# A change to a kernel

A Trainium2 kernel in raw Bass. Each change is traced through the code before it is run; then its result is given, and at the end why.

## The inputs

From the reference program:

~~~python
D_MODEL = 1024
BATCH = 1
SEQ = 1024
DEPTH = 1
CHUNK = 64
Q_BLOCK = 128
PLE_DIM = 256
D_FF = 4 * D_MODEL
EPS = 1e-6
GLA_HEADS = 4
GLA_DK = D_MODEL // 16
GLA_DV = D_MODEL // 8
GLA_GATE_RANK = 16
GLA_TAU = 16.0
GLA_WIDTH = GLA_HEADS * GLA_DV
MLA_HEADS = 8
MLA_NOPE = 64
MLA_ROPE = 32
MLA_V = 64
MLA_QK = MLA_NOPE + MLA_ROPE
MLA_Q_RANK = 256
MLA_KV_RANK = 128
MLA_WIDTH = MLA_HEADS * MLA_V
ROPE_THETA = 10000.0
D_MIX = GLA_WIDTH + MLA_WIDTH
IN_SPLITS = (GLA_HEADS * GLA_DK, GLA_HEADS * GLA_DK, GLA_WIDTH, GLA_GATE_RANK,
             GLA_WIDTH, MLA_Q_RANK, MLA_KV_RANK, MLA_ROPE)
D_IN = (GLA_HEADS * GLA_DK * 2 + GLA_WIDTH * 2 + GLA_GATE_RANK
        + MLA_Q_RANK + MLA_KV_RANK + MLA_ROPE)
POOL_WINDOWS = (2, 4, 8, 16)
N_POOL_GROUPS = len(POOL_WINDOWS)
POOL_WIDTH = D_MODEL // 2
POOL_GC = POOL_WIDTH // N_POOL_GROUPS
HEAD_DIM = 64
N_Q_HEADS = (D_MODEL // 2) // HEAD_DIM
N_KV_HEADS = 2
GROUP = N_Q_HEADS // N_KV_HEADS
WINDOW = 128
BLOCK = 128
def setup_inputs(seed=0):
    out = dict(first_inputs(seed))
    for name, value in second_inputs(seed + 1).items():
        if name != "x":
            out[name + "_2"] = value
    return out
def setup_inputs(seed=0):
    import zlib
    import numpy as np
    out = dict(_drawn_inputs(seed))
    spreads = {}
    factors = {'gla_gate_b': 2.89,
     'mla_q_norm': 6.879,
     'mla_kv_norm': 3.632,
     'qk_norm_q': 6.492,
     'qk_norm_k': 6.408,
     'ple_norm': 14.731,
     'b_ple_gate': 14.937,
     'b_in_2': 4.556,
     'attn_sinks_2': 8.0,
     'gla_gate_w2': 3.274,
     'gla_out_norm': 3.25}
    for name, (base, spread) in spreads.items():
        noise = np.random.default_rng([zlib.crc32(name.encode()), seed]).standard_normal(out[name].shape)
        drawn = base * np.exp(spread * noise) if base else spread * noise
        out[name] = __import__('jax').numpy.asarray(drawn.astype(out[name].dtype))
    for name, factor in factors.items():
        out[name] = (out[name] * factor).astype(out[name].dtype)
    return out
~~~

## The kernel

This version passes the check below. Parts that the changes do not touch are left out, as marked.

~~~python
import math
from contextlib import ExitStack
import concourse.bass as bass
import numpy as np
from concourse import mybir
F32 = mybir.dt.float32
F32R = mybir.dt.float32r
I32 = mybir.dt.int32
ACT = mybir.ActivationFunctionType
ALU = mybir.AluOpType
AX_X = mybir.AxisListType.X
P = 128
S = 1024
D = 1024
DT = D // P
# ... lines 16 to 36 left out
def build(nc, t):
    ctx = ExitStack()
    with ctx:
# ... lines 40 to 43 left out
        def sem(name):
            return ctx.enter_context(nc.semaphore(name))
        XB, PB, QB_, WB, TB, RB, CB = 0, 32, 96, 160, 184, 192, 204
# ... lines 47 to 50 left out
        w_hi, w_lo = at("w_hi", [P, 2, 1024], WB + 8, F32R), at("w_lo", [P, 2, 1024], WB + 16, F32R)
        T = at("T", [P, 2, S], TB)
        R = at("R", [P, S], RB)
        ssq = at("ssq", [P, S], RB + 4)
        sqs = at("sqs", [P, S], RB + 8)
        ones = at("ones", [P, P], CB)
        ident = at("ident", [P, P], CB + 0.5)
        col = at("col", [P, NCOL], CB + 1)
        small = at("small", [P, 64], CB + 1.5)
        eps_c, one_c, halfpi_c = small[:, 0:1], small[:, 1:2], small[:, 2:3]
        p_hi, p_lo = at("p_hi", [P, 2, S], QB_, F32R), at("p_lo", [P, 2, S], QB_ + 8, F32R)
        p_f = at("p_f", [P, 2, S], QB_ + 16)
        ppout = at("ppout", [P, DT, S], QB_ + 32)
        Z = at("Z", [P, 16, S], QB_)
        VT = at("VT", [P, WIN, 512], XB)
        Bc, E = at("Bc", [P, 2, S], XB + 16), at("E", [P, 2, S], XB + 24)
        EX = [at("EX1", [P, 2, S], PB + 56), E]
        KE = [at("KE0", [P, 2, S], TB), at("KE1", [P, 2, S], QB_ + 32)]
        QE = [at("QE0", [P, 2, WIN, 2, CHUNK], QB_ + 40), at("QE1", [P, 2, WIN, 2, CHUNK], PB + 48)]
        reset = at("reset", [P, S], RB + 4)
        gw2 = at("gw2", [P, 256], RB + 8)
        dmask = at("dmask", [P, P], RB + 9)
        lmask = at("lmask", [P, len(LEVELS), CHUNK], RB + 9.5, I32)
        SC = at("SC", [P, 2, 2, WIN, P], PB)
        ST8 = at("ST8", [P, 2, NCH, P], PB + 16)
        KDT = at("KDT", [P, WIN, 256], PB + 32)
        QX = at("QX", [P, 2, S], PB + 40)
        SQG = at("SQG", [P, 2, S], PB + 48)
        decay = small[:, 8:40]
        head_root = [KE[h // 2][:, h % 2, :] for h in range(GH)]
        head_gate = [E[:, 0, :], E[:, 1, :], Bc[:, 0, :], Bc[:, 1, :]]
        LSQ = at("LSQ", [P, 3, S], XB)
        LRT = at("LRT", [P, 2, S], XB + 16)
        QK = at("QK", [P, 2, 2, S], XB)
        SQ = at("SQ", [P, 2, S], XB + 16)
        SW = at("SW", [P, 2, S], XB + 24)
        RR = at("RR", [P, 2, S], PB)
        CT, SN = at("CT", [P, S], PB + 8), at("SN", [P, S], PB + 12)
        PT = at("PT", [P, 4, HALF], PB + 32)
        VA = at("VA", [P, 2, WIN, P], PB + 40)
        wq_h = at("wq_h", [P, 2, 192], RB)
        wk_h = at("wk_h", [P, 2, 64], RB + 1.5)
        wv_m = at("wv_m", [P, 512], RB + 2)
        freq = small[:, 52:53]
        mrow = at("mrow", [P, P], RB + 11)
        pos_i = at("pos_i", [P, S], XB + 28, I32)
        ang, kf, ki = at("ang", [P, S], PB + 56), at("kf", [P, S], PB + 60), at("ki", [P, S], XB + 24, I32)
        mx8 = small[:, 40:48]
        mxb = small[:, 48:52]
        Z2 = at("Z2", [P, 10, S], QB_)
        tabC, tabS = at("tabC", [P, S], QB_ + 40), at("tabS", [P, S], QB_ + 44)
        swq = at("swq", [P, 4, S], XB + 16)
        swk = at("swk", [P, S], QB_ + 48)
        kpad = at("kpad", [P, P + S], QB_ + 52)
        vpad = at("vpad", [P, WIN + 1, P], QB_ + 56.5)
        S2 = at("S2", [P, NQ, 256], QB_)
        P2 = at("P2", [P, NQ, 256], QB_ + 8)
        PT2 = at("PT2", [P, NQ, 2, P], QB_ + 40)
        DG = at("DG", [P, NQ, P], TB + 4)
        kb2 = at("kb2", [P, 2, 256], QB_ + 48)
        vb2 = at("vb2", [P, 2, 2, P], QB_ + 61)
        mask2 = at("mask2", [P, 2, 256], TB)
        qb2 = at("qb2", [P, 2, 4, P], RB + 8)
        wpool = at("wpool", [P, 4, P], RB + 4)
        icnt = at("icnt", [P, 4, 16], CB + 1.75)
        m8, e8, d8, r8 = (small[:, 48 + 0:56], small[:, 56:64], small[:, 8:16], small[:, 16:24])
        nm8 = small[:, 24:32]
        Xre = at("Xre", [P, DT, S], PB + 32)
        ps = ctx.enter_context(nc.psum_tensor("ps", [P, 8, HALF], F32))
        def banks(a, n):
            return ps[:, a:a + n, :].rearrange("p a b -> p (a b)")
        w_landed = [sem("w_landed0"), sem("w_landed1")]
        w_hi_done, w_lo_done = sem("w_hi_done"), sem("w_lo_done")
        mm_done, evac_done = sem("mm_done"), sem("evac_done")
        operand_hi, operand_ready = sem("operand_hi"), sem("operand_ready")
        sq_done, ssq_done, stat_done, r_done = sem("sq_done"), sem("ssq_done"), sem("stat_done"), sem("r_done")
        x_landed = [sem(f"x_landed{k}") for k in range(DT)]
        x_back = [sem("x_back0"), sem("x_back1")]
        p_landed, cst_landed, ones_set = sem("p_landed"), sem("cst_landed"), sem("ones_set")
        pp_mm, pp_evac, pp_spilled = sem("pp_mm"), sem("pp_evac"), sem("pp_spilled")
        act_step, dve_step, pool_step = sem("act_step"), sem("dve_step"), sem("pool_step")
        relu_sq = sem("relu_sq")
        pp_back, gated, pp_used, x_upd = sem("pp_back"), sem("gated"), sem("pp_used"), sem("x_upd")
        y_stored = sem("y_stored")
        g = {n: sem("gla_" + n) for n in (
            "consts", "w2", "zero", "logit", "lin", "soft", "cum", "exps", "kdec", "ln", "tr", "trc", "upd", "states",
            "lexp", "lq", "lk", "lmm", "lcp", "out", "oraw", "sq", "nst", "rn", "sig", "gated", "normed", "fin")}
        m = {n: sem("mla_" + n) for n in (
            "w0", "w1", "wv", "misc", "consts", "stat", "r", "lat", "angle", "sin", "job", "jev", "sq", "rr", "nrm",
            "swap", "swn", "rope", "scores", "corner", "red", "mx", "st", "exp", "pv", "inv", "ofree", "krot", "ln")}
        s = {n: sem("swa_" + n) for n in (
            "consts", "z", "pool", "ptmp", "pmm", "y", "vtr", "vtc", "zero", "swap", "rope", "swn", "blk", "vb", "qk", "sc", "mx",
            "exp", "den", "tra", "tca", "pv", "on", "otr", "otc", "spill", "sig", "mrg", "mt", "sqsum", "scaled")}
        fin, normed_out, x2_spilled = [sem("fin0"), sem("fin1")], sem("normed_out"), sem("x2_spilled")
        def bc(ap, shape):
            return ap.to_broadcast(shape)
        class Link:
            def __init__(self, eng, steps):
                self.eng, self.steps, self.n = eng, steps, 0
            def __call__(self, ins):
                ins.then_inc(self.steps, 1)
                self.n += 1
                self.eng.wait_ge(self.steps, self.n)
        def tile(ap, n):
            return ap[:, n, :] if isinstance(n, int) else ap[:, bass.ds(n, 1), :].rearrange("p a b -> p (a b)")
        def stream(eng, b0, n, body, n0=0, begun=0):
            with eng.Fori(begun, n // 2) as i:
                for j in range(2):
                    body(i * 2 + (b0 + j), i + b0 // 2, i * 2 + (n0 + j), j)
        def started(step):
            def body(b, turn, n, slot):
                return step(b, turn, n, slot, split_next=False)
            return body
        def normed(eng, b0, n, step, n0=0):
            started(step)(b0, b0 // 2, n0, 0)
            step(b0 + 1, b0 // 2, n0 + 1, 1)
            if n > 2:
                stream(eng, b0, n, step, n0, 1)
        block = ctx.enter_context(nc.Block())
        @block.sync
        def _(sp):
            def load(b, turn, n, slot):
                if not (isinstance(b, int) and b < 2):
                    sp.wait_ge(w_lo_done, b - 1)
                sp.dma_start(w_stage[:, slot, :], t["w_stream"][bass.ds(b * P, P), :]).then_inc(w_landed[slot], 16)
            load(0, 0, 0, 0)
            load(1, 0, 1, 1)
            stream(sp, 2, B_WOUT, load)
            sp.wait_ge(evac_done, B_WOUT)
            def head_weights(h, slot):
                if not isinstance(h, int) or h >= 2:
                    sp.wait_ge(m["job"], h * 12 - 20)
                sp.dma_start(wq_h[:, slot, :], t["w_uq"][bass.ds(h * P, P), :]).then_inc(m[f"w{slot}"], 16)
                sp.dma_start(wk_h[:, slot, :], t["w_uk"][bass.ds(h * P, P), :]).then_inc(m[f"w{slot}"], 16)
            def swap(h, slot):
                sp.wait_ge(m["nrm"], h * 2 + 2)
                if not isinstance(h, int) or h >= 1:
                    sp.wait_ge(m["rope"], h)
                sp.dma_start(SW[64:80, :, :], QK[80:96, slot, :, :]).then_inc(m["swap"], 16)
                sp.dma_start(SW[80:96, :, :], QK[64:80, slot, :, :]).then_inc(m["swap"], 16)
            head_weights(0, 0)
            head_weights(1, 1)
            swap(0, 0)
            with sp.Fori(0, MH // 2 - 1) as i:
                head_weights(i * 2 + 2, 0)
                swap(i * 2 + 1, 1)
                head_weights(i * 2 + 3, 1)
                swap(i * 2 + 2, 0)
            swap(MH - 1, 1)
            sp.wait_ge(m["st"], 12 * MH + 1)
            def residual(k, turn, slot):
                if not isinstance(k, int):
                    sp.wait_ge(x_back[slot], turn * 16)
                sp.dma_start(tile(X, k), t["xT"][bass.ds(k * P, P), :]).then_inc(x_back[slot], 16)
            residual(0, 0, 0)
            residual(1, 0, 1)
            with sp.Fori(0, 3) as i:
                for j in range(2):
                    load(i * 2 + (B_WOUT + 2 + j), None, None, j)
                    residual(i * 2 + (2 + j), i + 1, j)
            stream(sp, B_WOUT + 8, B_END - B_WOUT - 8, load)
            for k in range(DT):
                sp.wait_ge(fin[k % 2], k // 2 + 1)
                sp.dma_start(t["out"][k * P:(k + 1) * P, :], X[:, k, :]).then_inc(y_stored, 16)
            sp.wait_ge(y_stored, 16 * DT)
        @block.gpsimd
        def _(pool):
            link = Link(pool, pool_step)
            pool.dma_start(col[:, :], t["cols"]).then_inc(cst_landed, 16)
            pool.dma_start(ident[:, :], t["ident"]).then_inc(cst_landed, 16)
            pool.dma_start(p_f[:, :, :], t["pT"].rearrange("(k p) n -> p k n", p=P)).then_inc(p_landed, 16)
            for k in range(DT):
                pool.dma_start(X[:, k, :], t["xT"][k * P:(k + 1) * P, :]).then_inc(x_landed[k], 16)
            pool.memset(ones[:, :], 1.0).then_inc(ones_set, 1)
# ... lines 225 to 230 stand in the diff
            pool.dma_start(gw2[0:GRANK, :], t["gw2"]).then_inc(g["w2"], 16)
            pool.dma_start(lmask[:, :, :], t["lmask"]).then_inc(g["consts"], 16)
            pool.dma_start(dmask[:, :], t["dmask"]).then_inc(g["consts"], 16)
            pool.wait_ge(stat_done, 1)
            link(pool.memset(reset[:, :], 1.0))
            pool.memset(reset[:, :].rearrange("p (c k) -> p c k", k=CHUNK)[:, :, 0:1], 0.0).then_inc(g["cum"], 1)
            pool.wait_ge(g["tr"], WIN)
            pool.memset(QE[0][:, :, :, :, :], 0.0).then_inc(g["zero"], 1)
            pool.wait_ge(mm_done, B_WOUT)
            pool.memset(QE[1][:, :, :, :, :], 0.0).then_inc(g["zero"], 1)
            pool.wait_ge(evac_done, B_WOUT)
            pool.dma_start(wv_m[:, :], t["w_uv"]).then_inc(m["wv"], 16)
            pool.dma_start(freq[64:96, :], t["freq"]).then_inc(m["misc"], 16)
            pool.wait_ge(g["gated"], GH)
            pool.dma_start(pos_i[64:96, :], t["positions"].partition_broadcast(ROPE)).then_inc(m["misc"], 16)
            pool.wait_ge(g["out"], GH)
            pool.memset(QK[96:97, :, 1, :], -1.0).then_inc(m["consts"], 1)
            pool.wait_ge(m["consts"], 1)
            pool.memset(VA[:, 0, :, 64:128], 1.0).then_inc(m["consts"], 1)
            pool.wait_ge(m["consts"], 2)
            pool.memset(VA[:, 1, :, 0:64], 1.0).then_inc(m["consts"], 1)
            pool.wait_ge(m["consts"], 3)
            pool.memset(mrow[0:1, 0:64], 0.0).then_inc(m["consts"], 1)
            pool.wait_ge(m["consts"], 4)
            pool.memset(mrow[0:1, 64:128], NEG).then_inc(m["consts"], 1)
            pool.wait_ge(m["sin"], 2)
            with pool.Fori(0, MH) as h:
                pool.wait_ge(m["swap"], h * 32 + 32)
                pool.tensor_tensor(SW[64:96, :, :], SW[64:96, :, :], bc(SN[64:96, :].unsqueeze(1), [ROPE, 2, S]), ALU.mult)\
                    .then_inc(m["swn"], 1)
            pool.wait_ge(pp_spilled, 16)
            pool.wait_ge(operand_ready, O_H1 + 32)
            pool.dma_start(T[:, 1, :], t["pp_spill"][0:P, :]).then_inc(pp_back, 16)
            with pool.Fori(1, DT) as i:
                pool.wait_ge(pp_used, i)
                pool.wait_ge(pp_spilled, 16)
                pool.dma_start(T[:, 1, :], t["pp_spill"][bass.ds(i * P, P), :]).then_inc(pp_back, 16)
            pool.wait_ge(x_upd, DT)
            pool.dma_start(t["x_spill"].rearrange("(k p) n -> p k n", p=P), X[:, :, :]).then_inc(s["spill"], 16)
            pool.wait_ge(mm_done, B_WIN2)
            pool.dma_start(tabC[:, :], t["tabC"]).then_inc(s["consts"], 16)
            pool.dma_start(tabS[:, :], t["tabS"]).then_inc(s["consts"], 16)
            pool.dma_start(icnt[:, :, :], t["icnt"]).then_inc(s["consts"], 16)
            pool.wait_ge(r_done, 4)
            pool.dma_start(wpool[:, :, :], t["w_pool"]).then_inc(s["consts"], 16)
            pool.wait_ge(s["spill"], 16)
            pool.memset(kpad[:, 0:P], 0.0).then_inc(s["zero"], 1)
            pool.memset(vpad[:, 0, :], 0.0).then_inc(s["zero"], 1)
            pool.memset(swk[:, :], 0.0).then_inc(s["zero"], 1)
            pool.memset(swq[:, :, :], 0.0).then_inc(s["zero"], 1)
            pool.wait_ge(s["zero"], 4)
            for z, sw, tiles in ((8, swq[:, :, :], slice(4, 8)), (9, swk[:, :].unsqueeze(1), slice(8, 9))):
                pool.wait_ge(s["z"], z)
                for a in (0, 64):
                    for u, v in ((a, a + 8), (a + 8, a)):
                        pool.dma_start(sw[u:u + 8], Z2[v:v + 8, tiles, :]).then_inc(s["swap"], 16)
            pool.wait_ge(s["swap"], 128)
            pool.wait_ge(s["consts"], 64)
            for sw, n in ((swq[:, :, :], 4), (swk[:, :].unsqueeze(1), 1)):
                pool.tensor_tensor(sw, sw, bc(tabS[:, :].unsqueeze(1), [P, n, S]), ALU.mult).then_inc(s["swn"], 1)
            pool.wait_ge(s["pool"], 4)
            pool.dma_start(mask2[:, :, :], t["mask2"]).then_inc(s["consts"], 16)
            pool.wait_ge(mm_done, B_WO2)
            pool.wait_ge(s["spill"], 16)
            for k in range(DT):
                pool.dma_start(Xre[:, k, :], t["x_spill"][k * P:(k + 1) * P, :]).then_inc(x_landed[k], 16)
            for k in range(DT):
                pool.wait_ge(s["scaled"], k + 1)
                pool.wait_ge(x_landed[k], 32)
                pool.tensor_tensor(X[:, k, :], X[:, k, :], Xre[:, k, :], ALU.add).then_inc(s["mt"], 1)
            pool.wait_ge(s["mt"], DT)
            pool.dma_start(t["x_spill"].rearrange("(k p) n -> p k n", p=P), X[:, :, :]).then_inc(x2_spilled, 16)
            pool.wait_ge(x2_spilled, 16)
            pool.wait_ge(mm_done, B_MLP2 + 56)
            for k in range(DT):
                pool.dma_start(Xre[:, k, :], t["x_spill"][k * P:(k + 1) * P, :]).then_inc(x_landed[k], 16)
            for k in range(1, DT, 2):
                pool.wait_ge(normed_out, k + 1)
                pool.wait_ge(x_landed[k], 48)
                pool.tensor_tensor(X[:, k, :], X[:, k, :], Xre[:, k, :], ALU.add).then_inc(fin[1], 1)
        @block.scalar
        def _(act):
# ... lines 313 to 346 left out
            for k in range(DT):
                act.wait_ge(x_landed[k], 16)
# ... lines 349 to 483 left out
            def mlp(b0, hi, count0, last_group_steps):
                def up(gi):
                    def body(b, turn, n, slot, split_next=True):
# ... lines 487 to 490 left out
                        act.activation(tile(hi, n), T[:, slot, :], ACT.Copy).then_inc(operand_hi, 1)
# ... lines 492 to 516 left out
            def gate_step(b, turn, n, slot, split_next=True):
# ... lines 518 to 521 left out
                act.activation(T[:, 0, :], T[:, 0, :], ACT.Sigmoid, bias=one(col, n + C_BPLE)).then_inc(gated, 1)
# ... lines 523 to 604 left out
            def merged(i, first):
                for j in range(2):
                    for q in range(3):
# ... lines 608 to 612 left out
                        if q < 2:
                            act.wait_ge(evac_done, i * 6 + (B_MRG + o + 1))
                            settle()
                            act.activation(T[:, q, :], T[:, q, :], ACT.Sigmoid,
# ... lines 617 to 653 left out
        def _(v):
# ... lines 655 to 671 left out
            def add_square(norm, n):
                v.wait_ge(ssq_done, n + (9 * norm + 1))
                v.wait_ge(sq_done, n + (8 * norm + 1))
                v.tensor_tensor(ssq[:, :], ssq[:, :], sqs[:, :], ALU.add).then_inc(ssq_done, 1)
# ... lines 676 to 708 left out
            v.tensor_tensor(LSQ[:, 0, :], LSQ[:, 0, :], LSQ[:, 1, :], ALU.add).then_inc(m["lat"], 1)
# ... lines 710 to 717 left out
            for pr in range(2):
                v.tensor_scalar(KE[0][:, pr, :], banks(4 + 2 * pr, 2), col[:, C_GATEB + pr:C_GATEB + pr + 1], None,
                                ALU.add).then_inc(g["lin"], 1)
# ... lines 721 to 727 left out
            for pr in range(2):
                v.tensor_tensor_scan(Bc[:, pr, :], reset[:, :], KE[0][:, pr, :], 0.0, ALU.mult, ALU.add).then_inc(g["cum"], 1)
# ... lines 730 to 790 left out
            def states(pr):
                v.wait_ge(g["upd"], pr + 1)
                for c in range(NCH - 1):
# ... lines 794 to 796 left out
                    v.scalar_tensor_tensor(ST8[:, pr, c + 1, :], ST8[:, pr, c, :], decay[:, pr * NCH + c:pr * NCH + c + 1],
                                           u, ALU.mult, ALU.add).then_inc(g["states"], 1)
# ... lines 799 to 834 left out
            for c in (c1, c2, c3):
                link(v.scalar_tensor_tensor(ang[rows, :], kf[rows, :], -c, ang[rows, :], ALU.mult, ALU.add))
# ... lines 837 to 844 left out
            def rotate(h, slot):
# ... lines 846 to 853 left out
                v.tensor_tensor(qk, qk, SW[rows, :, :], ALU.add).then_inc(m["rope"], 1)
# ... lines 855 to 863 left out
            def invert(h, slot, half, piece, pieces):
# ... lines 865 to 869 left out
                ins = v.reciprocal(T[o, half, c], ps[sums, 4 + half, c])
                if piece == pieces - 1:
                    ins.then_inc(m["inv"], 1)
            def divide(h, n, slot, half):
# ... lines 874 to 877 left out
                v.tensor_tensor(dst, ps[o, 4 + half, :], T[o, half, 0:HALF], ALU.mult).then_inc(m["ofree"], 1)
# ... lines 879 to 931 left out
            def wout_step(b, turn, n, slot):
# ... lines 933 to 935 left out
                v.tensor_tensor(tile(X, n), tile(X, n), banks(2 * slot, 2), ALU.add).then_inc(evac_done, 1)
# ... lines 937 to 940 left out
            def mlp(b0, norm, hi, lo, count0, ready0, down, last):
# ... lines 942 to 944 left out
                def up(gi):
                    def body(b, turn, n, slot, split_next=True):
# ... lines 947 to 950 left out
                        tt = T[:, slot, :]
# ... lines 952 to 974 left out
            def acc_down(b, turn, n, slot):
                next_low(b, turn, slot)
                v.wait_ge(mm_done, b + 1)
                v.tensor_tensor(tile(X, n), tile(X, n), banks(2 * slot, 2), ALU.add).then_inc(evac_done, 1)
# ... lines 979 to 993 left out
            def gate_step(b, turn, n, slot, split_next=True):
# ... lines 995 to 997 left out
                v.tensor_tensor(T[:, 0, :], banks(2 * slot, 2), R[:, :], ALU.mult).then_inc(evac_done, 1)
                v.wait_ge(gated, n + 1)
                v.wait_ge(pp_back, n * 16 + 16)
                v.tensor_tensor(T[:, 0, :], T[:, 0, :], T[:, 1, :], ALU.mult).then_inc(pp_used, 1)
                v.wait_ge(pp_used, n + 1)
                v.tensor_tensor(tile(X, n), tile(X, n), T[:, 0, :], ALU.add).then_inc(x_upd, 1)
# ... lines 1004 to 1015 left out
            def pooled(gi):
# ... lines 1017 to 1020 left out
                while step < width:
                    dst = T[:, slot, :]
                    v.tensor_copy(dst[:, 0:step], src[:, 0:step]).then_inc(dve_step, 1)
                    link.n += 1
                    link(v.tensor_tensor(dst[:, step:S], src[:, step:S], src[:, 0:S - step], ALU.add))
                    src, step, slot = dst, step * 2, 1 - slot
                head = T[:, slot, 0:16]
# ... lines 1028 to 1048 left out
            v.tensor_tensor(q_z, q_z, swq[:, :, :], ALU.add).then_inc(s["rope"], 1)
            v.wait_ge(s["swn"], 2)
            v.tensor_tensor(kpad[:, P:P + S], Z2[:, 8, :], swk[:, :], ALU.add).then_inc(s["rope"], 1)
# ... lines 1052 to 1054 left out
            def shift(n, first):
# ... lines 1056 to 1059 left out
                v.scalar_tensor_tensor(S2[:, :, :], banks(0, 4).rearrange("p (h k) -> p h k", k=256), HD ** -0.5,
                                       bc(mk.unsqueeze(1), [P, NQ, 256]), ALU.mult, ALU.add).then_inc(s["sc"], 1)
# ... lines 1062 to 1069 left out
            def reciprocals(n):
                v.wait_ge(s["exp"], n * 9 + 9)
                v.tensor_tensor(r8, d8, e8, ALU.add).then_inc(s["sc"], 1)
# ... lines 1073 to 1085 left out
            def merged(i, first):
                for j in range(2):
                    n = i * 2 + j
                    for q in range(2):
# ... lines 1090 to 1097 left out
                        v.tensor_tensor(T[:, q, :], banks(2 * (o % 2), 2), R[:, :], ALU.mult).then_inc(evac_done, 1)
# ... lines 1099 to 1103 left out
                    v.tensor_tensor(T[:, 0, :], T[:, 0, :], banks(4, 2), ALU.mult).then_inc(s["ptmp"], 1)
                    v.tensor_tensor(T[:, 1, :], T[:, 1, :], banks(6, 2), ALU.mult).then_inc(s["ptmp"], 1)
                    v.wait_ge(s["ptmp"], n * 2 + 2)
                    v.sem_inc(evac_done, 1)
                    v.tensor_tensor(tile(X, n), T[:, 0, :], T[:, 1, :], ALU.add).then_inc(s["mrg"], 1)
# ... lines 1109 to 1135 left out
            def down2():
# ... lines 1137 to 1142 left out
                v.tensor_tensor(X[:, 7, :], X[:, 7, :], banks(2, 2), ALU.add).then_inc(evac_done, 1)
# ... lines 1144 to 1147 left out
            for k in range(DT):
                v.scalar_tensor_tensor(X[:, k, :], X[:, k, :], col[:, C_MLPPOST + k:C_MLPPOST + k + 1], R[:, :],
                                       ALU.mult, ALU.mult).then_inc(normed_out, 1)
                if k % 2 == 0:
                    v.wait_ge(normed_out, k + 1)
                    v.wait_ge(x_landed[k], 48)
                    v.tensor_tensor(X[:, k, :], X[:, k, :], Xre[:, k, :], ALU.add).then_inc(fin[0], 1)
# ... lines 1155 to 1498 left out
def _layout(i):
# ... lines 1500 to 1530 left out
    def vec(a):
# ... lines 1532 to 1534 left out
        return a.reshape(-1, P).T
# ... lines 1536 to 1560 left out
    return {
        "w_stream": c(stream), "xT": c(f["x"][0].T), "pT": c(f["p"][0, 0].T), "cols": c(cols),
# ... lines 1563 to 1571 left out
def kernel(**inputs):
# ... lines 1573 to 1583 left out
    return np.ascontiguousarray(r.results[0]["out_T"].T)[None]
~~~

## The check

Each version is built for the chip and then run in the instruction-level simulator with its race detector on. The run must end, and the outputs must be finite and agree with the reference within bounds. A version can fail by a data race, a semaphore race, a deadlock, NaN or inf, wrong values, a read of memory that it has not written, or a refusal by the build. The simulator fills memory that was never written with NaN and refuses most reads of bytes that still belong to an earlier tile.

## Change 1, to the kernel above

~~~diff
--- before.py
+++ after.py
@@ -225,6 +225,10 @@
             pool.memset(eps_c, EPS).then_inc(ones_set, 1)
             pool.memset(one_c, 1.0).then_inc(ones_set, 1)
             pool.memset(halfpi_c, math.pi / 2).then_inc(ones_set, 1)
+            pool.dma_start(T[:, 0, :], t["xT"][0:P, :]).then_inc(x_landed[0], 16)
+            pool.wait_ge(x_landed[0], 32)
+            pool.dma_start(T[:, 0, :], t["xT"][P:2*P, :], accum_op=ALU.add).then_inc(x_landed[1], 16)
+            pool.wait_ge(x_landed[1], 32)
             pool.wait_ge(pp_evac, 8)
             pool.dma_start(t["pp_spill"].rearrange("(k p) n -> p k n", p=P), ppout[:, :, :]).then_inc(pp_spilled, 16)
             pool.wait_ge(ssq_done, 9)
~~~

### Trace

1. The diff has one hunk, on the pool queue.
   - It comes after the `halfpi_c` memset and before `pool.wait_ge(pp_evac, 8)`.
   - Line A loads `t["xT"][0:P, :]` into `T[:, 0, :]` and adds 16 to `x_landed[0]`.
   - Line B waits `x_landed[0] >= 32`.
   - Line C loads `t["xT"][P:2*P, :]` with `accum_op=ALU.add` into the same bytes and adds 16 to `x_landed[1]`.
   - Line D waits `x_landed[1] >= 32`.
   - No shape, tag or allocation changes.

2. Is each operand legal? `T` is `[P, 2, S]` fp32 in SBUF, so `T[:, 0, :]` is `[128, 1024]`. `t["xT"]` rows 0:128 and 128:256 are 1024 wide, as in the existing loads of `X[:, k, :]`. The Trainium skill (DMA: Bandwidth & Descriptors) ties accumulate during DMA to the GpSimd queue, and this is that queue. The printed lines show no refusal.

3. Can line C read `T` before line A has landed? By then `x_landed[0]` has two increments of 16: the `X[:, 0, :]` load and line A. The value 32 needs both in full. The accumulate therefore finds row block 0 landed, and the same page's warning about accumulates beside another write of the same bytes is met for A and C. Line D likewise needs 16 from the `X[:, 1, :]` load and 16 from C. Both totals are reachable, and neither wait depends on another engine, so the hunk adds no deadlock.

4. Does anybody use `T[:, 0, :]` during this time? `T` sits at `TB`, shared with `KE[0]` and `mask2`. The mask load is far later. `KE[0]` is first written in the printed lines at `g["lin"]`. The left-out lines of the scalar and vector blocks might touch `T` early, and that cannot be decided here. No printed reader takes the sum, so the values are not visibly changed by it.

5. Who waits on `x_landed` at the start? The scalar block has `for k in range(DT): act.wait_ge(x_landed[k], 16)`. For k = 0, before the change, the only early increment was the `X[:, 0, :]` load, so 16 meant that this tile had landed. The next increment came at the first `Xre` reload.

6. Now two DMAs feed `x_landed[0]` with nothing between their issues that waits for the first. The pool queue issues `X[:, 0, :]`, seven more loads and the memsets, then line A. No `wait_ge` on `x_landed[0]` stands before A. Does queue order save it? The Trainium skill says DMAs through one engine or queue are not ordered in completion, and that two DMAs in flight on one semaphore can fill each other's counts. A value of 16 can be, for instance, 10 from the tile load and 6 from A, or all 16 from A. The scalar wait for 16 can thus be met by different increments, and A's increment is not ordered after that wait. The suspicion stands: this is a semaphore race, with a read of `X[:, 0, :]` behind it.

7. Same test for k = 1. Line C is issued after line B, which proves that `X[:, 0, :]` and A are complete. It does not order line C after the scalar engine's wait for `x_landed[1] >= 16`. Tiles 2 to 7 are untouched.

8. The later counts. After the hunk `x_landed[0]` and `x_landed[1]` stand at 32 instead of 16. After `mm_done >= B_WO2` the pool issues the reloads of `Xre[:, k, :]`, then for k = 0 waits `s["scaled"] >= 1` and `pool.wait_ge(x_landed[k], 32)`. That wait is already met, so the `tensor_tensor` with `Xre[:, 0, :]` can start while the reload is in flight. The same holds for k = 1. Nothing else printed orders that read after the reload, so this is a data race.

9. The final stage shifts too. The first reload brings the two semaphores to 48. The vector wait `v.wait_ge(x_landed[k], 48)` for k = 0 and the pool wait for 48 at k = 1 are then met before the second reload lands. That is the same fault again, later. All of these waits are lower bounds, so the surplus hangs nothing.

10. Ranking. The earliest fault is at the scalar engine's first wait on `x_landed[0]`: a threshold of 16 with two unordered increments of 16, on every schedule an ordering violation. The `Xre` races of steps 8 and 9 are just as certain but come much later in the run. If the detector took the two loads as ordered by their queue, the first report would be the data race on `Xre` instead. The forecast is a semaphore race on `x_landed[0]`.

Verdict before the run: it fails with a semaphore race (chance of passing: 3 in 100).

### Result

The version failed with a semaphore race.

~~~text
SemaphoreRace: Activation (I-537) waits for semaphore $112 x_landed0 >= 16, which can be met by Pool (I-359) (incremented it to 16) and also by Pool (I-371) (incremented it to 32): on hardware the wait may pass after either.
~~~

## Trying a fix

Step 6 found this fault: Pool I-359, reaching 16, is the `X[:, 0, :]` load, and I-371, reaching 32, is line A; Activation I-537 is the scalar wait. A separate count must serve lines A to D.

~~~diff
--- before.py
+++ after.py
@@ -128,4 +128,5 @@
         x_back = [sem("x_back0"), sem("x_back1")]
         p_landed, cst_landed, ones_set = sem("p_landed"), sem("cst_landed"), sem("ones_set")
+        t_landed = sem("t_landed")
         pp_mm, pp_evac, pp_spilled = sem("pp_mm"), sem("pp_evac"), sem("pp_spilled")
         act_step, dve_step, pool_step = sem("act_step"), sem("dve_step"), sem("pool_step")
@@ -226,8 +227,8 @@
             pool.memset(one_c, 1.0).then_inc(ones_set, 1)
             pool.memset(halfpi_c, math.pi / 2).then_inc(ones_set, 1)
-            pool.dma_start(T[:, 0, :], t["xT"][0:P, :]).then_inc(x_landed[0], 16)
-            pool.wait_ge(x_landed[0], 32)
-            pool.dma_start(T[:, 0, :], t["xT"][P:2*P, :], accum_op=ALU.add).then_inc(x_landed[1], 16)
-            pool.wait_ge(x_landed[1], 32)
+            pool.dma_start(T[:, 0, :], t["xT"][0:P, :]).then_inc(t_landed, 16)
+            pool.wait_ge(t_landed, 16)
+            pool.dma_start(T[:, 0, :], t["xT"][P:2*P, :], accum_op=ALU.add).then_inc(t_landed, 16)
+            pool.wait_ge(t_landed, 32)
             pool.wait_ge(pp_evac, 8)
             pool.dma_start(t["pp_spill"].rearrange("(k p) n -> p k n", p=P), ppout[:, :, :]).then_inc(pp_spilled, 16)
~~~

With `t_landed`, the wait for 16 sees only line A, and line C is issued after that wait, so 32 means both have landed. `x_landed` regains its counts of 16, 32 and 48, which also closes the `Xre` races of steps 8 and 9. One more semaphore is a small cost. The remaining risk is an early use of `T[:, 0, :]` in a left-out line, unordered with the two DMAs; the printed later uses are likely ordered through `g["w2"]`. Chance of passing: 85 in 100.

The patched version passed the check.

The patched version passed the check; it was not run on a chip. The patch cures the fault: the added DMAs and both their waits remain, and every `x_landed[k]` again has only its original increments. No order beyond the change's own is added. Lines B and D no longer also count the loads of `X[:, 0, :]` and `X[:, 1, :]`, which lines A to D do not need. The word "likely" about `g["w2"]` rests on left-out lines; the pass shows only that the check found no conflict on `T[:, 0, :]`.

## Why change 1 failed

For a wait for at least a count, an increment that it does not count but that could help to meet it is safe only if ordered after that wait or after the increments that it counts. Line A's increment was ordered after neither: Pool waits for neither before it issues line A, and the Trainium skill's page "DMA: Bandwidth & Descriptors" says that DMAs on one queue are not ordered in completion. Before the change, each `x_landed[k]` had one load ahead of the scalar wait.

A chip would be exposed too. Activation could read `X[:, 0, :]` before it has fully landed. By the code's arithmetic, the later `pool.wait_ge(x_landed[k], 32)` for k = 0 and 1 is met before the reload of `Xre` (not run).

The trace in hindsight. Step 6 decided it. The recounts of steps 8 and 9 hold: 32 after the hunk and 48 after the first reload, with the waits for 32 and 48 met one reload early. Step 4 left open, on left-out lines, whether another engine uses `T[:, 0, :]` early. The patched version makes the same accesses to it and passed, so the check finds no fault there. It also settles for the build the legality of the `accum_op` DMA in step 2. The second fault, of steps 8 and 9, was not reported by the failing run. The patched version lacks it, because its `x_landed` counts are the original ones.

To carry over. When an added DMA increments an existing semaphore, list every wait on that semaphore: a lower threshold may be met by either DMA, unless the added increment is ordered after that wait or after the increments that it counts, and every later absolute threshold is shifted. Queue order on Pool does not separate the two completions.
